# A change to a kernel

A Trainium2 kernel in Tile. Each change is traced through the code before it is run; then its result is given, and at the end why.

## The inputs

From the reference program:

~~~python
D_MODEL = 1024
BATCH = 1
SEQ = 256
DEPTH = 2
GRID_W = 64
CTX_LEN = 256
EPS = 1e-6
N_MOD = 6
SSD_HEADS = 16
SSD_HEAD_DIM = 64
SSD_INNER = SSD_HEADS * SSD_HEAD_DIM
SSD_GROUPS = 4
SSD_STATE = 128
SSD_CONV = 5
SSD_CHUNK = 128
SSD_BC = SSD_GROUPS * SSD_STATE
SSD_CONV_DIM = SSD_INNER + 2 * SSD_BC
SSD_STATE_COLS = SSD_CONV_DIM + 2 * SSD_HEADS
CF_CH = 1024
CF_KERNEL = 31
AB_IN = SSD_INNER + SSD_STATE_COLS + 2 * CF_CH
AB_OUT = SSD_INNER + CF_CH
HG_HEADS = 8
HG_DK = 128
HG_DV = D_MODEL // HG_HEADS
HG_KEY = HG_HEADS * HG_DK
HG_VAL = HG_HEADS * HG_DV
HG_CHUNK = 64
HG_IN = HG_KEY + 2 * HG_VAL + 2 * HG_KEY
N_EXPERTS = 16
N_EXPERT_GROUPS = 4
EXPERTS_PER_GROUP = N_EXPERTS // N_EXPERT_GROUPS
TOP_K = 2
D_EXPERT = 512
N_EVEN = (DEPTH + 1) // 2
N_ODD = DEPTH // 2
ROPE_THETA = 10000.0
NORM_EPS = 1e-6
NEG_INF = -1e30
TINY = 1e-30
D_FF = 2816
Q_BLOCK = 128
MLA_HEADS = 8
MLA_NOPE = 64
MLA_ROPE = 32
MLA_V = 64
MLA_Q_LORA = 256
MLA_KV_LORA = 128
GLA_HEADS = 4
def setup_inputs(seed=0):
    out = dict(first_inputs(seed))
    for name, value in second_inputs(seed + 1).items():
        if name != "x":
            out[name + "_2"] = value
    return out
def setup_inputs(seed=0):
    import zlib
    import numpy as np
    out = dict(_drawn_inputs(seed))
    spreads = {}
    factors = {'hg_lb': 4.181,
     'ffn_norm_2': 3.403,
     'mix_norm_2': 3.073,
     'mla_q_norm_2': 8.0,
     'mla_kv_norm_2': 8.0,
     'gla_b_a_2': 3.239,
     'gla_out_norm_2': 7.05,
     'nsa_pos_k_2': 8.0,
     'final_norm_2': 8.039,
     'nsa_pos_v_2': 8.0}
    for name, (base, spread) in spreads.items():
        noise = np.random.default_rng([zlib.crc32(name.encode()), seed]).standard_normal(out[name].shape)
        drawn = base * np.exp(spread * noise) if base else spread * noise
        out[name] = jnp.asarray(drawn.astype(out[name].dtype))
    for name, factor in factors.items():
        out[name] = (out[name] * factor).astype(out[name].dtype)
    return out
~~~

## The kernel

This version passes the check below. Parts that the changes do not touch are left out, as marked.

~~~python
from contextlib import ExitStack, contextmanager
from itertools import chain
import numpy as np
import concourse.bass as bass
import concourse.tile as tile
from concourse import mybir
import concourse._compat as _compat
def _quiet(msg, *args, **kwargs):
    pass
_compat.warn_once_per_call_stack = _quiet
_compat.log.warn_once_per_call_stack = _quiet
FT = mybir.dt.float32
FR = mybir.dt.float32r
I32 = mybir.dt.int32
AX = mybir.AxisListType
AF = mybir.ActivationFunctionType
OP = mybir.AluOpType
P = 128
D = 1024
# ... lines 20 to 26 stand in the diff
W0 = (1, 4)
SP_l0 = LD_l0 = 3000
SP_m0 = LD_m0 = 3000
SP_hg = LD_hg = 3000
# ... lines 31 to 41 left out
AFTER = 4
HALF = 5
RAW = 2
# ... lines 45 to 61 left out
                           for k0, nk, c0, cn in units])
def cols(v):
    v = np.asarray(v)
    return np.ascontiguousarray(np.moveaxis(v.reshape(*v.shape[:-1], -1, P), -1, 0))
# ... lines 66 to 73 stand in the diff
AHEAD = 1
HEAD = 0
BETWEEN = 1
FROM = 16
TAPS = (0, 0, 0, 0, 0, 0, 0, 0)
def ab_columns():
    at = {"c": 0, "b": 2048, "x": 1024, "t": 3072, "z": 0}
    out = []
    for n in AB:
        a = at[n]
        if n == "c":
            out += [(4128 + a, P), (3104 + a, P)]
            at[n] += P
        else:
            out += [(a, 32 if n == "t" else 256)]
            at[n] += 256
# ... lines 90 to 95 left out
ABIN = plan(1024, [(0, 512)] + running([32 if n == "t" else 256 for n in AB])[2:])
# ... lines 97 to 110 left out
VECS = dict(
    mod_b=(2, 6, KT), norm_mix_g=(2, KT), norm_ffn_g=(2, KT), c_sel=(8,), cf_dw_w=(8, 31), cf_dw_b=(8,), ssd_conv_w=(16, 5), ssd_conv_b=(16,),
    ssd_a_log=(32,), ssd_dt_bias=(32,), ssd_d=(8,), c_rows=(44,), ssd_norm_g=(8,), cf_ln_g=(8,), cf_ln_b=(8,), router_w=(KT, 32), router_b=(16,), c_quarters=(16,),
    c_slots=(P,), c_small=(24,), hg_lb=(2, KT), hg_norm_g=(1,), ffn_norm=(4, KT), mix_norm=(2, KT), c_freq=(48,), gla_b_a=(2,), gla_out_norm=(1,),
    mla_q_norm=(2,), mla_kv_norm=(1,), c_ends=(2, 15), nsa_pos_k=(16,), nsa_pos_v=(16,), nsa_ck_w2=(64,), nsa_cv_w2=(64,))
class Rows:
    def __init__(self, S, n, w, dt=FT, page=None):
        self.w, self.per = w, 1024 // w
        self.pages = [(page or S.page)(dt) for _ in range(-(-n // self.per))]
    def __getitem__(self, i):
        j = i % self.per * self.w
        return self.pages[i // self.per][:, j:j + self.w]
    def span(self, i, n):
        j = i % self.per * self.w
        return self.pages[i // self.per][:, j:j + n * self.w].rearrange("p (n w) -> p n w", n=n)
class Ctx:
    def __init__(self, ctx, tc, A):
# ... lines 128 to 130 left out
        self.raw = self.pool("raw", RAW, ctx)
        self.held = self.pool("held", 4, ctx)
        self.hl = self.pages = self.more = None
        self.turns = self.extra = 0
        self.first = ()
        self.dram_pool = self.pool("dram", 1, ctx, space=bass.MemoryType.DRAM)
        self.filler = iter(())
        self.vecs = self.const.tile([P, sum(int(np.prod(v)) for v in VECS.values())], FT, name="vecs")
        self.squares = self.const.tile([P, 7, P], FT, name="squares")
        self.ident, self.upto, self.past, self.before, self.onward = (self.squares[:, i] for i in range(5))
# ... lines 141 to 150 left out
    def stage(self, name, pages, raw=0, hl=4, banks=(8,)):
        with ExitStack() as st:
            self.split, self.ahead_of = globals()["SP_" + name], globals()["LD_" + name]
            self.banks = [self.pool(name + "ps", n, st, space=bass.MemoryType.PSUM, reuse_waits="tile") for n in banks]
            self.pages = self.work(name + "pg", st, pages)
            self.hl = self.work(name + "hl", st, hl) if hl else None
# ... lines 157 to 167 stand in the diff
        self.n += 1
        return f"{s}{self.n}"
    def bank(self, i=0):
        return self.banks[i].tile([P, 512], FT, name=self.name("ps"), tag="ps")
# ... lines 172 to 174 left out
        return self.held.tile([P, 1024], dt, name=self.name("x"), tag="x")
# ... lines 176 to 180 left out
    def vec(self, name):
        at = 0
        for n, shape in VECS.items():
            w = int(np.prod(shape))
            if n == name:
                v = self.vecs[:, at:at + w]
                return v.rearrange("p (a b) -> p a b", a=shape[0]) if len(shape) == 2 else v.rearrange(
                    "p (a b c) -> p a b c", a=shape[0], b=shape[1]) if len(shape) == 3 else v
            at += w
# ... lines 190 to 192 left out
    def fill(self, n=1):
        for _ in range(n):
            next(self.filler, None)
    def weights(self, name, units, base=0):
        return Weights(self, self.A[name], units, base)
# ... lines 198 to 203 left out
        V = self.nc.vector
        V.tensor_scalar(y.bitcast(I32), m.bitcast(I32), -0.5, 0x5f3759df, op0=OP.mult, op1=OP.add)
        for _ in range(n):
# ... lines 207 to 218 left out
    def rstd(self, pool, xs, width=D, room=None, late=False):
        n = len(xs)
        nc, V = self.nc, self.nc.vector
# ... lines 222 to 226 left out
        for i, t in [(i, t) for t in range(n) for i in range(2)] if late else [(i, t) for i in range(2) for t in range(n)]:
            nc.scalar.activation((room or self.page)()[:, :512], xs[t][:, i * 512:i * 512 + 512], AF.Square, scale=1.0 / 32, accum_out=s[:, i, t:t + 1])
# ... lines 229 to 234 left out
        V.tensor_scalar(m4, m, 0.25, None, op0=OP.mult)
        V.tensor_scalar(m16, m, 0.0625, None, op0=OP.mult)
        for to, w, a, b in ((u, m, y, y), (y, m4, u, u), (u, m16, y, m)):
            for t in range(2):
                V.tensor_scalar(z[:, t:t + 1], a[:, t:t + 1], w[:, t:t + 1], a[:, t:t + 1], op0=OP.mult, op1=OP.mult)
            if b is m:
# ... lines 241 to 246 left out
    def summed(self, ps, room):
        out = room()
        self.nc.scalar.activation(out, ps, AF.Copy)
        return out
    def rstd_cols(self, w, sums, scale, of=0):
        ps = self.bank(of)
        for t in range(4):
            self.nc.tensor.matmul(ps[:, t:t + 1], sums[:, t * P:(t + 1) * P], self.quad, start=True, stop=True)
# ... lines 255 to 258 left out
    def normed(self, xs, w, room=None):
        r = self.rstd(w, xs, room=room)
# ... lines 261 to 269 left out
    def turn(self, xn, segs, hi, lo, full=None, of=0):
        nc = self.nc
        T = P * len(xn)
        tmp = None
        for k in range(xn[0].shape[1] // P):
# ... lines 275 to 277 left out
            if segs[0][3] is None and full is None:
# ... lines 279 to 285 left out
            if full is not None:
# ... lines 287 to 298 left out
            if hi is not None:
# ... lines 300 to 307 left out
    def spread(self, col, of=0):
# ... lines 309 to 314 left out
                nc.vector.tensor_scalar(d, self.ident, col[:, 4 * q + k:4 * q + k + 1], None, op0=OP.mult)
                nc.tensor.matmul(ps[:, k * P:(k + 1) * P], self.ones, d, start=True, stop=True)
            nc.scalar.activation(out[:, q * 512:(q + 1) * 512], ps, AF.Copy)
        return out
# ... lines 319 to 332 stand in the diff
            self.loaded.append(raw)
    def whole(self):
        if not self.loaded:
            self.load()
        return self.loaded.pop(0)
    def paged(self):
        S = self.S
        with S.tc.high_priority(offset=PRIO):
# ... lines 341 to 344 left out
        self.at += 1
        return out
    def parts(self):
        S, nc = self.S, self.S.nc
        for k0, nk, c0, cn in self.units:
            if not self.loaded:
                self.load()
            raw = self.loaded.pop(0)
            step = max(1, 1024 // cn)
            for q in range(0, nk, step):
                m = min(step, nk - q)
                with ExitStack() as st:
# ... lines 357 to 361 left out
                    r = raw[:, q * cn:(q + m) * cn]
# ... lines 363 to 366 left out
    def __next__(self):
        return next(self.steps)
    def __iter__(self):
        return self.steps
def collect(W, n):
    k = 0
    while k < n:
        u, h, l = next(W)
# ... lines 375 to 377 left out
def along(S, W, hT, tiles, n=KT, cn=512, of=0):
# ... lines 379 to 384 left out
def across(S, W, hT, v, pairs=2):
    n = v.stop - v.start
    for _ in range(pairs):
# ... lines 388 to 390 left out
        for k, wh, wl in collect(W, KT):
            for f in range(2):
                fs = slice(f * P, (f + 1) * P)
                S.mm3(out[f], (wh[:, fs], wl[:, fs]), (hT[0][k][:, v], hT[1][k][:, v]), k == 0 and f % per == 0,
                      k == KT - 1 and f % per == per - 1)
        yield from out
def conditions(S):
    nc = S.nc
    cs = S.load("c2", [P, 2, KT])
    S.cond = S.const.tile([P, KT, 32], FT, name="cond")
    nc.vector.memset(S.cond, 0.0)
    nc.scalar.activation(S.cond[:, :, 0:2], cs.rearrange("p c k -> p k c"), AF.Silu)
    S.sel, S.quarters = S.vec("c_sel"), S.vec("c_quarters")
    S.mcol = [S.const.tile([P, 6, KT, 2], FT, name=f"mcol{l}") for l in range(2)]
    S.mod_b = S.vec("mod_b")
def first_parts(S, W, k, half, pages):
    nc = S.nc
    ps = S.bank(FPB)
    for kk in range(KT):
        j = kk % 4 * 32
        nc.tensor.matmul(ps[j:j + 32, :256], S.cond[:, kk], pages[kk // 4][:, kk % 4 * 256:kk % 4 * 256 + 256], start=kk < 4, stop=kk >= 4)
    rows = half()[:, :256]
# ... lines 413 to 419 left out
def modulation(S, l, W, of):
    nc = S.nc
    for g in range(0 if l else 1, 3):
        ps = S.bank(of)
        for k in range(KT):
            w = W.whole()
            for j in range(4):
                nc.tensor.matmul(ps[32 * j:32 * j + 32], S.cond[:, k], w[:, j * 512:j * 512 + 512], start=k == 0, stop=k == KT - 1)
            if k < KT - 1:
                yield
        rows = S.page()[:, :512]
        nc.scalar.activation(rows, ps, AF.Copy)
        pc = S.bank(of)
        for f in range(4):
            nc.tensor.matmul(pc[:, 8 * f:8 * f + 8], rows[:, f * P:(f + 1) * P], S.sel, start=True, stop=True)
        split = lambda v: v.rearrange("p i (h f) -> p (i h) f", h=2)
        two = slice(2 * g, 2 * g + 2)
        nc.vector.tensor_tensor(S.mcol[l][:, two].rearrange("p i (h f) c -> p (i h) f c", h=2),
                                pc[:, :32].rearrange("p (f j c) -> p j f c", f=4, j=4),
                                split(S.mod_b[:, l, two])[:, :, :, None].to_broadcast([P, 4, 4, 2]), op=OP.add)
        yield
def part(S, l, i):
    return S.mcol[l][:, PART.index(i)]
def affine(S, l, scale, shift, g):
    t = S.const.tile([P, 2, 2, KT], FT, name=S.name("sc"))
# ... lines 445 to 448 left out
def project(S, name, oT, xin, out, m2):
    nc = S.nc
    nt = len(out)
    W = S.weights(name, OUT)
    halves = slice(0, 512), slice(512, 1024)
    with ExitStack() as st:
        w = S.work("out", st)
        banks = [[S.bank() for _ in range(nt)] for _ in halves]
        for k0 in (0, 4):
            for v, row in zip(halves, banks):
                for k, wh, wl in collect(W, 4):
                    for t in range(nt):
                        tv = slice(t * P, (t + 1) * P)
                        S.mm3(row[t], (oT[0][k0 + k][:, tv], oT[1][k0 + k][:, tv]), (wh, wl), k0 + k == 0, k0 + k == KT - 1)
                if k0 == 0:
                    continue
                for t in range(nt):
                    tmp = row[t]
                    if m2 is not None:
# ... lines 468 to 474 left out
    with S.tc.high_priority(offset=PRIO):
        for t, x in enumerate(X):
            S.nc.sync.dma_start(x, S.A["ctx" if t < 2 else "x"][t % 2 * P:t % 2 * P + P])
    return X
def even_mixer(S, l, gains, X):
    nc, V = S.nc, S.nc.vector
    st = ExitStack()
# ... lines 482 to 488 stand in the diff
            units.append(M.paged())
            if k in W0:
                W.load()
    xn = [S.page() for _ in X]
    plain = Rows(S, 8, 512)
    hT = [Rows(S, 8, 512, FR) for _ in range(2)]
    sc = S.const.tile([P, 2, KT], FT, name="sc")
    four = [S.bank() for _ in range(4)]
    with S.tc.manual_schedule(engines={nc.tensor.engine, nc.scalar.engine, V.engine}):
        r = S.rstd(w, X, room=half, late=True)
# ... lines 499 to 505 left out
        firsts = [first_parts(S, M, k, half, units[k]) for k in range(KT)]
        for k in range(KT):
# ... lines 508 to 514 left out
            if k in AT0:
                next(firsts[0])
        next(firsts[1])
        for k, wh, wl in collect(W, KT):
# ... lines 519 to 522 left out
            last = nc.scalar.activation(hT[0][k], plain[k], AF.Copy), V.tensor_sub(hT[1][k], plain[k], hT[0][k].bitcast(FT))
            for f in range(4):
                if f == BEF[k > 0]:
                    for g in firsts[k + 2:k + 3] + firsts[k + 1:k + 2]:
# ... lines 527 to 538 stand in the diff
    for i, n in enumerate(AB):
        if i == 3:
            S.first = ()
        if n == "t":
            with S.tc.high_priority(offset=RATES):
                coming = ssd_rates(S, W, hT, w, half)
# ... lines 545 to 600 stand in the diff
        v = slice(h * 512, h * 512 + 512)
        banks = along(S, W, cT, range(4))
        for t in range(4):
            a = first[t][:, v]
            V.tensor_tensor(a, a, m2[t // 2][:, v], op=OP.mult)
            V.tensor_tensor(X[t][:, v], X[t][:, v], a, op=OP.add)
        for t, b in enumerate(banks):
# ... lines 608 to 613 stand in the diff
    nc, V = S.nc, S.nc.vector
    cfw, cfb = S.vec("cf_dw_w"), S.vec("cf_dw_b")
    u = S.page()[:, :752].rearrange("p (r c) -> p r c", r=8)
    y3, gate, value = (b.rearrange("p (r c) -> p r c", r=8) for b in (y, *banks))
# ... lines 618 to 620 left out
    nc.scalar.activation(mid, gate, AF.Tanh, scale=0.5)
    V.scalar_tensor_tensor(mid, mid, 1.0, value, op0=OP.add, op1=OP.mult)
# ... lines 623 to 638 left out
    with S.tc.high_priority(offset=-LATE):
        for j in taps:
            V.scalar_tensor_tensor(y3, u[:, :, j:j + 64], cfw[:, c, j:j + 1], y3, op0=OP.mult, op1=OP.add)
def short_conv(S, b, pre, to, taps, bias):
    nc, V = S.nc, S.nc.vector
    nc.scalar.activation(pre, b, AF.Copy)
    nc.scalar.activation(to, b, AF.Identity, scale=taps[:, 2:3], bias=bias)
    pre, a = (v.rearrange("p (r c) -> p r c", r=2) for v in (pre, to))
    for j in (0, 1, 3, 4):
        d = j - 2
        o, i = slice(max(0, -d), 256 - max(0, d)), slice(max(0, d), 256 - max(0, -d))
        V.scalar_tensor_tensor(a[:, :, o], pre[:, :, i], taps[:, j:j + 1], a[:, :, o], op0=OP.mult, op1=OP.add)
    nc.scalar.activation(to, to, AF.Silu)
class Moments:
    def __init__(self, S, w, y):
        self.S, self.w, self.y, self.done = S, w, y, 0
    def square(self):
        return self.w.tile([P, 512], FT, name=self.S.name("lsq"), tag="lsq", bufs=2)
    def upto(self, n):
        S, nc, y = self.S, self.S.nc, self.y
        for k in range(self.done, n):
            if k == 0:
                self.mat = self.w.tile([P, P], FT, name="mean", bufs=1)
                self.near = self.w.tile([P, 512], FT, name="near", bufs=1)
                nc.scalar.activation(self.mat, S.ones, AF.Copy, scale=1.0 / P)
                ps = S.bank(2)
                nc.tensor.matmul(ps, self.mat, y[0], start=True, stop=True)
                nc.scalar.activation(self.near, ps, AF.Copy)
                self.ps = S.bank(2)
            with S.tc.high_priority(offset=-LATE):
                nc.vector.tensor_tensor(y[k], y[k], self.near, op=OP.subtract)
            sq = self.square()
            nc.scalar.activation(sq, y[k], AF.Square)
            for i, row in enumerate((y[k], sq)):
                j = 64 * i + k % 2 * 32
                nc.tensor.matmul(self.ps[j:j + 32], S.ones[:, :32], row, start=k < 2, stop=k >= 6)
        self.done = max(n, self.done)
    def sums(self):
        out = self.square()
        self.S.nc.scalar.activation(out, self.ps, AF.Copy)
        return out, self.square(), self.mat
def conformer_norm(S, y, w, sums, dg, mat):
    nc, V = S.nc, S.nc.vector
    lng, lnb = S.vec("cf_ln_g"), S.vec("cf_ln_b")
    V.tensor_scalar(mat[0:64], S.quad[0:64].to_broadcast([64, P]), 1.0 / D, None, op0=OP.mult)
    V.memset(mat[64:128], 0.0)
    mean = S.bank(1)
    nc.tensor.matmul(mean, mat, sums, start=True, stop=True)
    m = w.tile([P, 14], FT, name="moments", bufs=1)
    pick = m[:, 12:14]
    V.memset(pick, 0.0)
    for i in range(2):
        V.tensor_copy(pick[64 * i:64 * i + 64, i:i + 1], S.quad[64 * i:64 * i + 64])
    ps = S.bank(2)
    for t in range(4):
        nc.tensor.matmul(ps[:, 2 * t:2 * t + 2], sums[:, t * P:(t + 1) * P], pick, start=True, stop=True)
    V.tensor_scalar(m[:, 0:8].rearrange("p (i t) -> p i t", i=2), ps[:, 0:8].rearrange("p (t i) -> p i t", i=2), 1.0 / D, None, op0=OP.mult)
    V.tensor_tensor(m[:, 8:12], m[:, 0:4], m[:, 0:4], op=OP.mult)
    V.tensor_tensor(m[:, 8:12], m[:, 4:8], m[:, 8:12], op=OP.subtract)
    r = S.rsqrt(w, m[:, 8:12], 1.0, 4)
    rows = S.bank(1)
    for t in range(4):
        d = dg[:, t * P:(t + 1) * P]
        V.tensor_scalar(d, S.ident, r[:, t:t + 1], None, op0=OP.mult)
        nc.tensor.matmul(rows[:, t * P:(t + 1) * P], S.ones, d, start=True, stop=True)
    out = [Rows(S, 8, 512, FR) for _ in range(2)]
    for k in range(8):
        V.tensor_tensor(y[k], y[k], mean, op=OP.subtract)
        V.tensor_tensor(y[k], y[k], rows, op=OP.mult)
        nc.scalar.activation(y[k], y[k], AF.Silu, scale=lng[:, k:k + 1], bias=lnb[:, k:k + 1])
        nc.scalar.activation(out[0][k], y[k], AF.Copy)
        V.tensor_sub(out[1][k], y[k], out[0][k].bitcast(FT))
    return out
def log1p(S, e, q, s):
    V = S.nc.vector
    V.tensor_scalar(q, e, 2.0, None, op0=OP.add)
    V.reciprocal(q, q)
    V.tensor_tensor(s, e, q, op=OP.mult)
    V.tensor_tensor(q, s, s, op=OP.mult)
    V.tensor_scalar(e, q, 1.0 / 17, 1.0 / 15, op0=OP.mult, op1=OP.add)
    for n in (13, 11, 9, 7, 5, 3, 1):
        V.tensor_tensor(e, e, q, op=OP.mult)
        if n > 1:
            V.tensor_scalar(e, e, 1.0 / n, None, op0=OP.add)
    V.scalar_tensor_tensor(e, e, 1.0, s, op0=OP.add, op1=OP.mult)
    V.tensor_scalar(e, e, 2.0, None, op0=OP.mult)
def ssd_rates(S, W, hT, w, half):
    nc, V = S.nc, S.nc.vector
    T = lambda name: w.tile([P, 4, 32], FT, name=name, bufs=1)
    ps = S.bank(1)
    for k, wh, wl in collect(W, KT):
        S.mm3(ps[0:32], (wh, wl), (hT[0][k], hT[1][k]), k == 0, k == KT - 1)
    raw = half()[0:32]
    nc.scalar.activation(raw, ps[0:32], AF.Copy)
    ps = S.bank(1)
    for t in range(4):
        nc.tensor.matmul(ps[:, t * 32:(t + 1) * 32], raw[:, t * P:(t + 1) * P], S.ident[0:32, 0:32], start=True, stop=True)
# ... lines 736 to 738 left out
    b = S.vec("ssd_dt_bias")
    nc.scalar.activation(a, S.vec("ssd_a_log"), AF.Exp)
# ... lines 741 to 743 left out
    V.tensor_scalar(dt, dt, 0.0, None, op0=OP.max)
    log1p(S, e, q, s)
    V.tensor_tensor(dt, dt, e, op=OP.add)
    yield
    V.scalar_tensor_tensor(la, dt, -1.0, a[:, None, :].to_broadcast([P, 4, 32]), op0=OP.mult, op1=OP.mult)
    ps = S.bank(1)
    for t in range(4):
        f, r = la[:, t, 0:16], la[:, t, 16:32]
        for i, (m, v) in enumerate(((S.upto, f), (S.past, f), (S.onward, r), (S.before, r), (S.ones, f), (S.ones, r))):
# ... lines 753 to 769 left out
    ps = S.bank(1)
    for t in range(4):
        for d in range(2):
            nc.tensor.matmul(ps[:, t * P:(t + 1) * P], laz[:, d, t], (S.upto, S.onward)[d], start=d == 0, stop=False)
# ... lines 774 to 779 left out
def ssd(S, w, half, xT, bct, wd, ex, ar):
    nc, V = S.nc, S.nc.vector
    dsk = S.vec("ssd_d")
# ... lines 783 to 788 left out
    ind = S.vec("c_rows")
# ... lines 790 to 800 left out
    def turned(t):
        v = slice(t * P, (t + 1) * P)
        x, b = S.page(), half()
        for q, (rows, to) in enumerate(((xT, x[:, 0:512]), (xT, x[:, 512:]), (bct, b))):
# ... lines 805 to 809 left out
    def step(t, d):
# ... lines 811 to 818 left out
        for q in range(2):
# ... lines 820 to 825 left out
            if state[d] is None:
# ... lines 827 to 831 left out
    def tokens(t, before):
# ... lines 833 to 838 left out
        ps = S.bank(1)
        for g in range(4):
            nc.tensor.matmul(ps[:, g * P:(g + 1) * P], bct[g][:, v], bct[4 + g][:, v], start=True, stop=True)
# ... lines 842 to 845 left out
        for q in range(2):
            yb = S.bank(1)
            for g in (2 * q, 2 * q + 1):
                M = []
                for d in range(2):
# ... lines 851 to 857 left out
                    M.append(e)
                for d in range(2):
                    for r in range(4):
                        h = 4 * g + r
                        i, k = h % 2 * 64, h % 8 // 2 * P
                        nc.tensor.matmul(yb[i:i + 64, k:k + P], x[:, h * 64:h * 64 + 64], M[d][:, r], start=g % 2 == 0 and d == 0 and r < 2,
                                         stop=g % 2 == 1 and d == 1 and r >= 2, skip_group_check=True)
            y = half()
            for k in range(4):
                kv = slice(k * P, (k + 1) * P)
                V.scalar_tensor_tensor(y[:, kv], xT[4 * q + k][:, v], dsk[:, 4 * q + k:4 * q + k + 1], yb[:, kv], op0=OP.mult, op1=OP.add)
            for d in range(2):
                if before[d] is None:
                    continue
                pb, ps = S.bank(1), S.bank(1)
                for k in range(4):
                    kk = 4 * q + k
                    kv, fv = slice(k * P, (k + 1) * P), slice(kk * P, (kk + 1) * P)
                    nc.tensor.matmul(pb[:, kv], before[d][:, fv], bct[4 + kk // 2][:, v], start=True, stop=True)
# ... lines 877 to 880 left out
                if d == 0 and before[1] is not None:
                    V.tensor_tensor(y, y, off, op=OP.add)
            V.tensor_tensor(xT.span(4 * q, 2)[:, :, v], pairs(y)[:, 0:2], pairs(off)[:, 0:2], op=OP.add)
            V.tensor_tensor(xT.span(4 * q + 2, 2)[:, :, v], pairs(y)[:, 2:4], pairs(off)[:, 2:4], op=OP.add)
# ... lines 885 to 906 left out
def router_consts(S):
    S.router_w = S.vec("router_w")
    S.router_b = S.vec("router_b")
    S.slots = S.vec("c_slots")
    s = S.vec("c_small")
    S.firsts, S.ahead, S.rows1 = s[:, 0:4], s[:, 4:20].rearrange("p (i j) -> p i j", i=4), s[:, 20:24]
    S.scratch = S.dram_pool.tile([1024, D], FT, name="scratch")
# ... lines 914 to 920 left out
def route(S, w, hf, nt):
    nc, V = S.nc, S.nc.vector
    n = nt * 4
    T = lambda name, *k: w.tile([P, *k], FT, name=S.name(name), tag=name, bufs=1)
    half_b = w.tile([P, 16], FT, name="half_b", bufs=1)
    V.tensor_scalar(half_b, S.router_b, 0.5, None, op0=OP.add)
    ps = S.bank()
    for k in range(KT):
# ... lines 929 to 932 left out
    ps = S.bank()
# ... lines 934 to 946 left out
    V.tensor_reduce(gm, gs, axis=AX.X, op=OP.max)
    V.tensor_tensor(gs, gs, gm.to_broadcast([P, nt, 4]), op=OP.is_ge)
    V.tensor_tensor(gs, gs, S.firsts[:, None, :].to_broadcast([P, nt, 4]), op=OP.mult)
    V.tensor_reduce(gm, gs, axis=AX.X, op=OP.max)
    V.tensor_tensor(gs, gs, gm.to_broadcast([P, nt, 4]), op=OP.is_equal)
    more, same = T("r_more", n, 4, 4), T("r_same", n, 4, 4)
    other, own = flat[:, :, None, :].to_broadcast([P, n, 4, 4]), flat[:, :, :, None].to_broadcast([P, n, 4, 4])
    V.tensor_tensor(more, other, own, op=OP.is_gt)
    V.tensor_tensor(same, other, own, op=OP.is_equal)
    V.tensor_tensor(same, same, S.ahead[:, None].to_broadcast([P, n, 4, 4]), op=OP.mult)
    V.tensor_tensor(more, more, same, op=OP.add)
    rank = T("r_rank", nt, 4, 4)
    V.tensor_reduce(rank.rearrange("p t g i -> p (t g i)"), more.rearrange("p n i j -> p (n i) j"), axis=AX.X, op=OP.add)
    mk = T("r_mk", nt, 4, 4)
    V.tensor_scalar(mk, rank, 1.5, None, op0=OP.is_lt)
    V.tensor_tensor(mk, mk, gs[:, :, :, None].to_broadcast([P, nt, 4, 4]), op=OP.mult)
    m16, r16 = mk.rearrange("p t g i -> p t (g i)"), rank.rearrange("p t g i -> p t (g i)")
    V.scalar_tensor_tensor(sc, sc, 1.0, m16, op0=OP.add, op1=OP.mult)
    V.tensor_reduce(gm, sc, axis=AX.X, op=OP.add)
    V.reciprocal(gm, gm)
    V.tensor_tensor(sc, sc, gm.to_broadcast([P, nt, 16]), op=OP.mult)
# ... lines 968 to 977 left out
    ps = S.bank()
# ... lines 979 to 987 left out
def every_expert(S, w, hf, X, l, sc, gate):
    nt = len(X)
    nc, V = S.nc, S.nc.vector
    per = P * KT * 512
# ... lines 992 to 995 left out
    at = 0
    def load(name, e, i):
        nonlocal at
        at += 1
        to, a = parts[at % 2], S.A[name]
        nc.sync.dma_start(to, bass.AP(tensor=a.tensor, offset=a.offset + (l * 16 + e) * per + i // 2 * P * 2048 + i % 2 * 1024, ap=[[2048, P], [1, 1024]]))
        return to
    for e in range(16):
        for t0 in range(0, nt, 2):
# ... lines 1005 to 1011 left out
            for t, act in enumerate(acts):
                nc.scalar.activation(act, banks[t], AF.Silu)
                V.tensor_tensor(act, act, banks[2 + t], op=OP.mult)
            for t, act in enumerate(acts):
# ... lines 1016 to 1018 left out
                for i in range(2):
# ... lines 1020 to 1025 left out
                    V.scalar_tensor_tensor(tmp, banks[2 + i], sc[:, t0 + t, e:e + 1], gate[t0 + t][:, v], op0=OP.mult, op1=OP.mult)
                    V.tensor_tensor(X[t0 + t][:, v], X[t0 + t][:, v], tmp, op=OP.add)
def route_all(S, w, X, segs):
    nc, V = S.nc, S.nc.vector
    nt = len(X)
    xn = [y for t in range(0, nt, 2) for y in S.normed(X[t:t + 2], w)]
    hf = Rows(S, 8, nt * P)
    S.turn(xn, segs, None, None, full=hf)
    with S.tc.high_priority(offset=PRIO // 2):
# ... lines 1035 to 1053 left out
    V = S.nc.vector
# ... lines 1055 to 1063 left out
        S.tc.declare_no_dep(d.ins, o.ins, reason="rows of other tokens or choices")
# ... lines 1065 to 1075 left out
def moe_wide(S, X, segs, gates):
    nc, V = S.nc, S.nc.vector
    nt = len(X)
    rows = S.scratch[:2 * nt * P]
    with ExitStack() as st:
        w = S.work("moe", st)
        Wg, Wu, Wd = (S.weights(n, [x for _ in range(16) for x in p]) for n, p in (("moe_w_gate", EG), ("moe_w_up", EG), ("moe_w_down", ED)))
        S.fill(HEAD)
        for W in (Wg, Wu):
            W.load(2)
        gate = gates()
        _, hf, H, aux, pos, sc, count = route_all(S, w, X, segs)
        def gather(e):
# ... lines 1089 to 1091 left out
            xe = [Rows(S, 8, 256, FR) for _ in range(2)]
# ... lines 1093 to 1114 left out
        def up(xe, i):
            sv = slice(i * P, (i + 1) * P)
            gu = []
            for W in (Wg, Wu):
                b = S.bank()
                for k, wh, wl in collect(W, KT):
                    S.mm3(b, (xe[0][k][:, sv], xe[1][k][:, sv]), (wh, wl), k == 0, k == KT - 1)
                gu.append(b)
            act = w.tile([P, 512], FT, name=S.name("act"), tag="act")
            nc.scalar.activation(act, gu[0], AF.Silu)
# ... lines 1125 to 1140 left out
        S.split, keep = 0, S.split
        act = up(xe, 0)
        S.split = keep
        with tc_if(S, count, nt * P, P):
            every_expert(S, w, hf, X, 0, sc, gate)
# ... lines 1146 to 1185 left out
        for t in range(nt):
            for q in range(2):
# ... lines 1188 to 1195 left out
                V.tensor_tensor(tmp, b, gate[t][:, v], op=OP.mult)
# ... lines 1197 to 1199 left out
def moe_narrow(S, X, scale, shift, gate, beside):
    nc, V = S.nc, S.nc.vector
    nt = len(X)
    with ExitStack() as st:
        w = S.work("moe", st)
        per = P * KT * 512
        Wg, Wu, Wd = (S.weights(n, [x for _ in range(16) for x in p], 16 * per) for n, p in (("moe_w_gate", EG), ("moe_w_up", EG), ("moe_w_down", ED)))
        for W in (Wg, Wu, Wg, Wu, Wd, Wg, Wu)[:(RAW + S.extra) // 2]:
            W.load(2)
        xn, hf, _, aux, pos, sc, count = route_all(S, w, X, [(0, nt, scale, shift, None)])
        def gather(e):
# ... lines 1211 to 1214 left out
            xe = Rows(S, 8, 256)
# ... lines 1216 to 1239 left out
        sums = [[S.bank(2) for _ in range(2)] for _ in range(nt)]
        lo, hi = slice(0, 64), slice(64, 128)
        def up(xe, i):
            sv = slice(i * 64, i * 64 + 64)
            b = S.bank()
            for u in range(2):
                g, up = Wg.whole(), Wu.whole()
                for k in range(4):
                    kk = 4 * u + k
                    for r, W in ((hi, g), (lo, up)):
                        nc.tensor.matmul(b[r], xe[kk][:, sv], W[:, k * 512:k * 512 + 512], start=kk == 0, stop=kk == KT - 1)
            act = w.tile([P, 512], FT, name=S.name("act"), tag="act")
            nc.scalar.activation(act[lo], b[hi], AF.Silu)
            V.tensor_tensor(act[lo], act[lo], b[lo], op=OP.mult)
            return act
        def down(e, act, a, back):
# ... lines 1256 to 1269 left out
            for t in range(nt):
                for j in range(2):
                    for h, r in enumerate((lo, hi)):
                        nc.tensor.matmul(sums[t][h], back[r, t * P:(t + 1) * P], y[j][r], start=e + j == 0, stop=e == 15 and j == 1)
# ... lines 1274 to 1276 left out
        with tc_if(S, count, nt * P, HALF_CAP):
            every_expert(S, w, hf, X, 1, sc, gate)
            nobody(S, aux, sc)
        place, last = list(places(0, p)), iter(())
        for e in range(16):
            if e % 4 == 1 and e < 12:
                more, p = gather(e + 3)
# ... lines 1284 to 1286 left out
            if e % 4 == 3 and e < 15:
                xe = more
            new = up(xe, (e + 1) % 4) if e < 15 else None
            next(last, None)
            last = down(e, act, *place.pop(0))
            next(last)
            act = new
        next(last)
        for t in range(nt):
            for h in range(2):
                v = slice(h * 512, h * 512 + 512)
                tmp = S.page()[:, :512]
                V.tensor_tensor(tmp, sums[t][h], gate[t][:, v], op=OP.mult)
# ... lines 1300 to 1303 left out
    same = s // 64 == l // 64
# ... lines 1305 to 1307 left out
def lower_bounds(S, w):
    nc, V = S.nc, S.nc.vector
    lb = S.vec("hg_lb")
    t = w.tile([P, 4, KT], FT, name="lbt", bufs=1)
    V.tensor_tensor(t[:, 0], lb[:, 0], lb[:, 1], op=OP.max)
    V.tensor_tensor(lb, lb, t[:, 0:1].to_broadcast([P, 2, KT]), op=OP.subtract)
# ... lines 1314 to 1316 left out
    V.tensor_tensor(lb, lb, t[:, 0:1].to_broadcast([P, 2, KT]), op=OP.mult)
# ... lines 1318 to 1322 left out
def odd_mixer(S, xin, sc, sh):
    nc, V = S.nc, S.nc.vector
    st = ExitStack()
    w = S.work("hg", st)
    half = lambda dt=FT: w.tile([P, 512], dt, name=S.name("half"), tag="half", bufs=HALF_HG)
    hT = [Rows(S, 8, 512, FR) for _ in range(2)]
    S.norm_T(xin, [(0, 2, sc[:, 1], sh[:, 1], None), (2, 2, sc[:, 0], sh[:, 0], "to")], *hT)
    W = S.weights("hg_w_in", HGIN)
# ... lines 1331 to 1339 left out
    g = S.vec("hg_norm_g")
    V.tensor_scalar(g, g, 0.25, None, op0=OP.mult)
# ... lines 1342 to 1385 left out
    oT = [Rows(S, 8, 256, FR) for _ in range(2)]
    for t in range(2):
        heads_norm(S, w, o[t], 8, 0.25)
        V.tensor_tensor(o[t], o[t], sg[t], op=OP.mult)
# ... lines 1390 to 1392 left out
def heads_norm(S, w, x, n, scale=1.0):
    nc, V = S.nc, S.nc.vector
# ... lines 1395 to 1401 left out
def recurrence(S, w, half, d, h0, k, lf, q, vals, ob, one, see):
    nc, V = S.nc, S.nc.vector
# ... lines 1404 to 1428 left out
        ps = S.bank(1)
# ... lines 1430 to 1435 left out
    room = [pair[d][:, 0:256], *(pair[j][:, c:c + 256] for j, c in (((1, 0), (0, 0), (1, 256)) if d else ((0, 0), (1, 0), (0, 256))))]
    room[0] = pair[1 - d][:, 256:512]
    hv = lambda f: slice((h0 + f) * P, (h0 + f + 1) * P)
    fv = lambda f: slice(f * P, (f + 1) * P)
    for f in range(2):
        for t in range(2):
            nc.tensor.matmul(room[0][:, fv(f)], kt[0][:, (2 * f + t) * P:(2 * f + t + 1) * P], vals[t][:, hv(f)], start=t == 0, stop=t == 1)
    for n, c in enumerate(order[:3]):
        t, rows = c // 2, slice(c % 2 * 64, c % 2 * 64 + 64)
        for f in range(2):
            nc.tensor.matmul(room[1 + n][:, fv(f)], kt[1][rows, (2 * f + t) * P:(2 * f + t + 1) * P], vals[2 + t][rows, hv(f)], start=True, stop=True)
# ... lines 1447 to 1456 left out
    ps = S.bank(1)
# ... lines 1458 to 1469 left out
        t, rows = c // 2, slice(c % 2 * 64, c % 2 * 64 + 64)
# ... lines 1471 to 1480 left out
def ffn(S, xs, g, idx):
    nc, V = S.nc, S.nc.vector
# ... lines 1483 to 1486 left out
    with ExitStack() as st:
# ... lines 1488 to 1492 left out
        for c0, cn in chunks(2816):
            gate = along(S, Wg, hT, range(nt), cn=cn)
# ... lines 1495 to 1508 left out
        done = dict.fromkeys(out, 0)
# ... lines 1510 to 1522 left out
def rope_tables(S):
    nc, V = S.nc, S.nc.vector
    S.rope = {}
    pos = S.A["positions_2"]
    with ExitStack() as st:
# ... lines 1528 to 1530 left out
        at = lambda off, ap: bass.AP(tensor=pos.tensor, offset=pos.offset + off, ap=ap)
# ... lines 1532 to 1536 left out
        T = lambda name: w.tile([P, 3, 48], FT, name=name, bufs=1)
# ... lines 1538 to 1547 left out
        V.tensor_scalar(n, r, float(np.pi), None, op0=OP.is_gt)
# ... lines 1549 to 1553 left out
        S.rope = {16: (tab[:, 0, :, 0:16], tab[:, 1, :, 0:16]), 32: (tab[:, 0, :, 16:48], tab[:, 1, :, 16:48])}
def rotate(S, x, out, width, tile, tmp, rows=P):
    V = S.nc.vector
# ... lines 1557 to 1560 left out
    V.tensor_tensor(a, four(x), cos, op=OP.mult)
    V.tensor_tensor(b, four(x), sin, op=OP.mult)
# ... lines 1563 to 1572 left out
def hybrid_mixer(S, x, g, name):
    nc, V = S.nc, S.nc.vector
    st = ExitStack()
    w = S.work("hy", st)
    half = lambda dt=FT: w.tile([P, 512], dt, name=S.name("half"), tag="half", bufs=HALF_HY)
# ... lines 1578 to 1582 left out
    V.tensor_scalar(r8, rr, 0.125, None, op0=OP.mult)
    W = S.weights("hy_w_in", HYIN)
# ... lines 1585 to 1614 left out
    for t, b in enumerate(along(S, W, hT, range(2))):
        raw = half()
        nc.scalar.activation(raw, b, AF.Copy, scale=r[t])
        nc.scalar.activation(sg[t], raw, AF.Tanh, scale=0.5)
        V.scalar_tensor_tensor(sg[t], sg[t], 1.0, raw, op0=OP.add, op1=OP.mult)
    lin = next(linear)
    for _ in latent:
        pass
    go = S.vec("gla_out_norm")
    V.tensor_scalar(go, go, 0.5, None, op0=OP.mult)
    for t in range(2):
        heads_norm(S, w, lin[t], 4)
        V.tensor_tensor(lin[t], lin[t], sg[t], op=OP.mult)
    S.turn([lin[t] for t in range(2)], [(0, 2, go, None, None)], [oT[0][4 + k] for k in range(4)], [oT[1][4 + k] for k in range(4)], of=2)
    for _ in project(S, name, oT, x, x, None):
        pass
    st.close()
def linear_attention(S, w, half, qk, ha, wa, one, see):
    nc, V = S.nc, S.nc.vector
# ... lines 1634 to 1636 left out
    ps = S.bank(2)
# ... lines 1638 to 1641 left out
    ps = S.bank(2)
# ... lines 1643 to 1650 left out
    V.scalar_tensor_tensor(a, a, 0.0, e, op0=OP.min, op1=OP.subtract)
    V.tensor_tensor_scan(g, one, a, 0.0, op0=OP.mult, op1=OP.add)
# ... lines 1653 to 1660 left out
    V.tensor_tensor(kd, kd, qk[1], op=OP.mult)
    V.tensor_tensor(qa, qa, qk[0], op=OP.mult)
    V.tensor_tensor(qi, qi, qk[0], op=OP.mult)
    ps = S.bank(2)
# ... lines 1665 to 1670 left out
        rows = slice(64 * i, 64 * i + 64)
        ps = S.bank(2)
# ... lines 1673 to 1686 left out
    for c in range(4):
        t, j = c // 2, c % 2
        rows = slice(64 * j, 64 * j + 64)
# ... lines 1690 to 1697 left out
        ps = S.bank(2)
        for f in range(2):
            for i in range(2):
                h = 2 * f + i
                at = f * 256 + t * P + 64 * i
# ... lines 1703 to 1717 left out
def latent_attention(S, w, half, lat, mask, masked, eye, oT):
    nc, V = S.nc, S.nc.vector
    gq, gk = S.vec("mla_q_norm"), S.vec("mla_kv_norm")
    cT = [Rows(S, 3, 256, FR) for _ in range(2)]
# ... lines 1722 to 1725 left out
    W = S.weights("mla_w_uq", UQ)
# ... lines 1727 to 1731 left out
    W = S.weights("mla_w_ukv", UKV)
# ... lines 1733 to 1805 left out
def sparse_mixer(S, x, g, name):
    nc, V = S.nc, S.nc.vector
    st = ExitStack()
    w = S.work("nsa", st)
    half = lambda dt=FT: w.tile([P, 512], dt, name=S.name("half"), tag="half", bufs=HALF_NSA)
# ... lines 1811 to 1816 left out
    W = S.weights("nsa_w_in", NSAIN)
# ... lines 1818 to 1833 left out
    for br in range(2):
        for t, b in enumerate(along(S, W, hT, range(2))):
            raw, rot = half()[:, :256].rearrange("p (h c) -> p h c", h=4), half().rearrange("p (h d c) -> p h d c", h=4, d=2)
# ... lines 1837 to 1846 left out
    ps = S.bank()
# ... lines 1848 to 1851 left out
    ps = S.bank(1)
# ... lines 1853 to 1858 left out
        V.tensor_scalar(a, a, 0.5, 0.5, op0=OP.mult, op1=OP.add)
# ... lines 1860 to 1898 left out
        ps = S.bank(1)
# ... lines 1900 to 1978 left out
    for _ in out:
        pass
    st.close()
def compressed(S, w, half, wide):
    nc, V = S.nc, S.nc.vector
    kc = w.tile([P, 4, 15], FT, name="kc", bufs=1)
    vc = S.page().rearrange("p (g c) -> p g c", g=4)
    own = S.load("c_own", [60, 256], pool=w)
# ... lines 1987 to 1993 left out
        ps = S.bank(1)
# ... lines 1995 to 2002 left out
    ps = S.bank(1)
# ... lines 2004 to 2009 left out
    ps = S.bank(1)
# ... lines 2011 to 2021 left out
    ps = S.bank(1)
# ... lines 2023 to 2025 left out
def block_ends():
    t = np.arange(P)[:, None, None] + P * np.arange(2)[None, :, None]
    own = np.arange(60)[:, None] // 15 == np.arange(256)[None, :] // 64
    return (16 * np.arange(15) + 31 <= t).astype(np.float32), own.astype(np.float32)
def final_norm(S, xs, name, out=None):
# ... lines 2031 to 2156 left out
~~~

## The check

Each version is built for the chip and then run in the instruction-level simulator with its race detector on. The run must end, and the outputs must be finite and agree with the reference within bounds. A version can fail by a data race, a semaphore race, a deadlock, NaN or inf, wrong values, a read of memory that it has not written, or a refusal by the build. The simulator fills memory that was never written with NaN and refuses most reads of bytes that still belong to an earlier tile. Tile gives a tile its slot at its first write; tiles of one tag take their slots in the order in which the code first writes them, while other ready work may be reordered; a deadlock over slots is found when the kernel is built.

## Change 1, to the kernel above

~~~diff
--- before.py
+++ after.py
@@ -20,7 +20,7 @@
 KT = 8
 EPS = 1e-6
 PRIO = 3000
-LST = 1
+LST = OWN = 1
 FPB = 1
 AT0 = (3, 5)
 BEF = (0, 0)
@@ -66,8 +66,8 @@
 PART = (1, 0, 2, 4, 3, 5)
 MODU = plan(1024, [(c, 2048) for c in range(0, 6144, 2048)])
 MOD0 = [(0, 8, 256 * k, 256) for k in range(KT)] + MODU[KT:]
-AB = "ccccbbbbtxxxxcccczzzz"
-SCANS = (13, 14, 15, 16)
+AB = "ccbbbbtxxxxczczczczcc"
+SCANS = (11, 13, 15, 17)
 XE = 16
 REST = 6
 OUTAT = 8
@@ -157,11 +157,12 @@
             self.more, self.extra = self.work(name + "raw", st, raw) if raw else None, raw
             yield
         self.pages, self.extra = None, 0
-    def room(self):
-        i = self.turns % (RAW + self.extra)
-        self.turns += 1
-        pool = self.raw if i < RAW else self.more
-        return pool.tile([P, 2048], FT, name=self.name("raw"), tag="raw")
+    def room(self, own=None):
+        i = self.turns % (RAW + self.extra) if own is None else own
+        self.turns += own is None
+        if i < RAW:
+            return self.raw.tile([P, 2048], FT, name=self.name("raw"), tag=f"raw{i}", bufs=1)
+        return self.more.tile([P, 2048], FT, name=self.name("raw"), tag="raw")
     def work(self, name, st, bufs=2):
         return self.pool(name, bufs, st, reuse_waits="tile")
     def name(self, s):
@@ -319,14 +320,14 @@
 class Weights:
     def __init__(self, S, ap, units, base):
         self.S, self.ap, self.units, self.off = S, ap, list(units), base
-        self.loaded, self.at = [], 0
+        self.loaded, self.at, self.room = [], 0, None
         self.steps = self.parts()
     def load(self, n=1):
         S = self.S
         for k0, nk, c0, cn in self.units[self.at:self.at + n]:
             w = nk * cn
             with S.tc.high_priority(offset=S.ahead_of):
-                raw = S.room()
+                raw = S.room(self.room)
                 S.nc.sync.dma_start(raw[:, :w], bass.AP(tensor=self.ap.tensor, offset=self.ap.offset + self.off, ap=[[w, P], [1, w]]))
             self.off += P * w
             self.at += 1
@@ -482,7 +483,8 @@
     w = S.work("ab", st)
     half = lambda dt=FT: w.tile([P, 512], dt, name=S.name("half"), tag="half", bufs=HALF)
     M, W = S.weights("mod_w", MOD0), S.weights("ab_w_in", ABIN)
-    S.filler = chain(modulation(S, 0, M, 2), modulation(S, 1, S.weights("mod_w", MODU, 1024 * 6144), 0))
+    later = S.weights("mod_w", MODU, 1024 * 6144)
+    S.filler = chain(modulation(S, 0, M, 2), modulation(S, 1, later, 0))
     units = []
     with S.tc.manual_schedule(engines={nc.sync.engine}):
         for k in range(KT):
@@ -527,12 +529,14 @@
                         next(g)
                 fs = slice(f * P, (f + 1) * P)
                 S.mm3(four[f], (wh[:, fs], wl[:, fs]), (hT[0][k], hT[1][k]), k == 0, k == KT - 1)
+    if OWN:
+        W.room, M.room, later.room = 0, 1, 1
     W.load()
     S.first = last if LST else ()
     cfw, sw, sb = (S.vec(n) for n in ("cf_dw_w", "ssd_conv_w", "ssd_conv_b"))
     V.tensor_scalar(cfw, cfw, 0.5, None, op0=OP.mult)
     ycf = Rows(S, 8, 512, page=S.keep)
-    bct, xT = (Rows(S, 8, 512) for _ in range(2))
+    rows = {}
     done = dict.fromkeys(AB, 0)
     conv, scan = iter(()), None
     ln = Moments(S, w, ycf)
@@ -545,56 +549,52 @@
                 next(coming)
             continue
         banks = four[2 * i:2 * i + 2] if i < 2 else list(across(S, W, hT, slice(0, 512), 1))
+        for _ in conv:
+            pass
+        if n != "c" and n not in rows:
+            rows[n] = Rows(S, 8, 512)
         c = done[n]
         done[n] += 1 if n == "c" else 2
         if n == "c":
-            for _ in conv:
-                pass
             conv = gated_conv(S, w, banks, c, ycf[c])
             next(conv)
         elif n == "z":
-            while next(scan, None):
-                pass
             for f, b in enumerate(banks):
-                z = half()
-                nc.scalar.activation(z, b, AF.Silu)
-                V.tensor_tensor(xT[c + f], xT[c + f], z, op=OP.mult)
+                nc.scalar.activation(rows[n][c + f], b, AF.Silu)
         else:
             for f, b in enumerate(banks):
-                short_conv(S, b, half(), (bct if n == "b" else xT)[c + f], sw[:, c + f + (8 if n == "b" else 0)], sb[:, c + f + (8 if n == "b" else 0):c + f + (9 if n == "b" else 1)])
+                short_conv(S, b, half(), rows[n][c + f], sw[:, c + f + (8 if n == "b" else 0)], sb[:, c + f + (8 if n == "b" else 0):c + f + (9 if n == "b" else 1)])
         if i > 1:
             S.fill(2 if i in TWICE else 1)
-        if i >= FROM:
-            ln.upto(done["c"] - 1)
-        if i == AB.index("t") + AFTER:
+        if scan is None and min(done["b"], done["x"]) == 8:
+            xT, bct = rows["x"], rows["b"]
             scan = ssd(S, w, half, xT, bct, *next(coming))
         if i in SCANS:
             next(scan)
     for _ in conv:
         pass
     S.fill(REST)
-    ln.upto(8)
     clear(S, S.scratch)
     W = S.weights("ab_w_out", ABOUT)
-    g = S.vec("ssd_norm_g")
+    for _ in scan:
+        pass
+    gate, g = rows["z"], S.vec("ssd_norm_g")
     oT = [Rows(S, 8, 512, FR) for _ in range(2)]
+    ps = S.bank(1)
     for k in range(KT):
+        V.tensor_tensor(xT[k], xT[k], gate[k], op=OP.mult)
         nc.scalar.activation(oT[0][k], xT[k], AF.Copy, scale=g[:, k:k + 1])
         V.scalar_tensor_tensor(oT[1][k], xT[k], g[:, k:k + 1], oT[0][k].bitcast(FT), op0=OP.mult, op1=OP.subtract)
-    ps = S.bank(1)
-    for k in range(KT):
         sq = half()
         nc.scalar.activation(sq, xT[k], AF.Square)
         S.sum_in(ps, k, sq)
     r = S.rstd_cols(w, S.summed(ps, half), 1.0 / D, 1)
     first = [S.page() for _ in range(4)]
     for h in range(2):
-        if h == BETWEEN:
-            cT = conformer_norm(S, ycf, w, *ln.sums())
         for t, b in enumerate(along(S, W, oT, range(4))):
             nc.scalar.activation(first[t][:, h * 512:h * 512 + 512], b, AF.Copy, scale=r[:, t:t + 1])
-    if BETWEEN > 1:
-        cT = conformer_norm(S, ycf, w, *ln.sums())
+    ln.upto(8)
+    cT = conformer_norm(S, ycf, w, *ln.sums())
     m2 = [S.spread(part(S, l, 2)[:, :, c], 2) for c in (1, 0)]
     X = tokens(S)
     for h in range(2):
@@ -608,6 +608,7 @@
             a = first[t][:, v]
             V.tensor_tensor(a, b, m2[t // 2][:, v], op=OP.mult)
             V.tensor_tensor(X[t][:, v], X[t][:, v], a, op=OP.add)
+    later.room = None
     st.close()
     return X
 def gated_conv(S, w, banks, c, y):
~~~

### Trace

**Step 1. The diff, hunk by hunk.**
- Constants: `OWN = 1`; `AB` is reordered; `SCANS` becomes `(11, 13, 15, 17)`.
- `Ctx.room`: the shared tag `raw` of pool `raw` becomes tags `raw0` and `raw1`, `bufs=1` each; an argument `own` names one without advancing `turns`.
- `Weights`: a field `room`, passed in `load`.
- `even_mixer` head: the layer-1 modulation weights get the name `later`.
- After the first loop: `W.room, M.room, later.room = 0, 1, 1`; `bct, xT` become a dict `rows`.
- Main loop: `conv` is drained on every block but `t`, `z` goes to its own pages, the scan starts on a count, `ln.upto` leaves the loop.
- Tail: scan drain, gating, then moments and `conformer_norm` after both `along` halves.
- End: `later.room = None`.

**Step 2. Does the new `AB` still fit the packed columns?**
`"ccbbbbtxxxxczczczczcc"` has c at 0, 1, 11, 13, 15, 17, 19, 20; b at 2 to 5; t at 6; x at 7 to 10; z at 12, 14, 16, 18. That is 8 c, 4 b, 1 t, 4 x and 4 z, 21 letters as before. `ab_columns` and `ABIN` both walk `AB`, and `ABIN` replaces the first two entries by `(0, 512)`, which needs two 256-wide blocks first; they are `cc`. `four[2 * i:2 * i + 2] if i < 2` therefore gives gate/value pairs. `done` steps b, x and z by 2 up to 8, and c by 1 up to 8. The column offsets advance in the same order as `done`, so the names agree.

**Step 3. Do the raw slots close a cycle?**
Trips one and two: `W0 = (1, 4)` loads two units of 4 x 512 while `W.room` is still None, so `turns` 0 and 1 give `raw0` and `raw1`, provided no hidden earlier caller moved `turns`. Both are consumed by `collect(W, KT)` before the fields are set. The next `W.load()` takes `raw0`, whose readers stand earlier in the code.

Middle trip: `parts` loads only under `if not self.loaded`, then pops at once. The previous `raw0` tile has had its last split traced by then, since the generator advances only after its pieces. No W tile waits unread while a second W tile needs `raw0`.

M: `whole` loads and pops in one call; its four matmuls follow before the yield. The next `whole` takes `raw1` after those readers. `later` starts only when `modulation(S, 0, ...)` has ended, because of `chain`. One tile per slot is live in code order, so no slot waits on a reader that comes after its new owner.

Last trip: `ABOUT` has `room` None and rotates. `later` can hold nothing unread in its list then, as `whole` never leaves an entry. `later.room = None` returns it to rotation before `st.close()`. This part has no cycle.

**Step 4. Does the fixed rotation hurt later stages?**
A tile on a turn below `RAW` now waits for one particular predecessor in its slot. `moe_narrow` preloads two at a time, at most `RAW + S.extra` tiles for an even total. For a total of 8, the order Wg, Wu, Wg, Wu fills all turns; `up(xe, 0)` frees the first four and the next `up` the rest, and the first new load lands on the oldest turn. The stage totals stand in lines left out, and a change of modulus between stages cannot be followed there. No printed consumer frees a newer turn while needing the slot of an older unread one.

**Step 5. Who writes `rows`, and when is it first read?**
At i=2, `rows["b"]` is made and `short_conv` writes `to` by the Identity activation before its taps accumulate. At i=7 the same happens for x; at i=12 z's rows are made and written by the Silu activation. Each `Rows(S, 8, 512)` is 4 pages. At i=10 `done["x"]` becomes 8 and `done["b"]` is already 8, so `xT, bct` are bound and `ssd` is built after all sixteen rows are traced. `next(coming)` was first called at i=6 in the `t` branch, so `*next(coming)` is the second value, as before. The first `next(scan)` is at i=11, then 13, 15, 17; four advances, as the passing version made. `scan is None` prevents a second start.

**Step 6. Is the gating still the same product?**
`nc.scalar.activation(rows[n][c + f], b, AF.Silu)` reads PSUM and writes fp32 SBUF, legal for ScalarE. The multiply now reads `xT[k]` and `gate[k]` after `for _ in scan: pass`, so every `tokens` write to `xT.span` precedes it in code and Tile orders the pair. Squares are taken after the multiply too. `ps = S.bank(1)` precedes the loop, and `S.sum_in(ps, k, sq)` remains one run over k, with no other bank write between.

**Step 7. Do four more pages deadlock the page pool?**
Printed long holders during the scan: `hT` 8, `bct` 4, `xT` 4, plus the scan's own pages and one `u`. The old scan was drained at the first z, i=17, while `hT` still had readers. Now three z pages are held at the fourth `next(scan)`, and four in the drain, but the drain comes after the last `across`, so the 8 `hT` pages are no longer needed. The drain is lighter by 4; the four advances in the loop are heavier by at most 3. The tail is lighter as well: `cT` (8) formerly met `oT` (8) and `first` (4); now `conformer_norm` follows the last use of `oT`. The pool size and the scan's allocations are left out, so a residue of doubt remains here.

**Step 8. Can the drain of `conv` or the moved moments misbehave?**
Draining an exhausted iterator does nothing. After the loop the last `conv` is drained, so all `ycf` rows exist before `ln.upto(8)`. Its first trip writes `mat` and `near`, then takes `self.ps` from pool 2; `start=k < 2` and `stop=k >= 6` cover two row strips per kind. `sums` copies it before `conformer_norm` rewrites `mat`, and a write after the matmul reads is tracked. The two `lsq` slots turn over in code order. `X = tokens(S)` still follows the last use of `ycf`.

**Step 9. Fill counts.**
Fills run for 18 of the indices 2 to 20, both before and after; the gap moves from i=8 to i=6. `TWICE` is left out, so a shift by one fill cannot be excluded, nor is one shown. Layer 0 needs 16 advances, met by the plain 18, so `part(S, l, 2)` is written before `spread`.

**Step 10. Weighing.**
No printed line gives a wrong operand, an unwritten read or a slot cycle. The riskiest new access is the `gate[k]` pages held through the scan. The likeliest failure, if any, would be a deadlock over pages or raw slots found by the build. The forecast is that the version passes.

Verdict before the run: it passes the check (chance of passing: 77 in 100).

### Result

The version passed the check.

## Why change 1 passed

A near version deadlocked:

~~~text
DeadlockException: Deadlock detected!
Tile raw27_136 (needed by I-137, InstDMACopy from kernel.py::331) is waiting for a slot of tag 'raw0' of pool 'raw2' (bufs=1); all of that tag's slots are held by raw20_122.
Tile raw275_1829 (needed by I-1830, InstDMACopy from kernel.py::331) is waiting for a slot of tag 'raw1' of pool 'raw2' (bufs=1); all of that tag's slots are held by raw213_1482.
If the tiles on a line above must be live at the same time, raise bufs= for their tag or give some of them another tag.
  line 2155, in kernel: with tile.TileContext(nc) as tc:
~~~

From that version to this one:

~~~diff
--- before.py
+++ after.py
@@ -485,6 +485,4 @@
     M, W = S.weights("mod_w", MOD0), S.weights("ab_w_in", ABIN)
     later = S.weights("mod_w", MODU, 1024 * 6144)
-    if OWN:
-        W.room, M.room, later.room = 0, 1, 1
     S.filler = chain(modulation(S, 0, M, 2), modulation(S, 1, later, 0))
     units = []
@@ -532,4 +530,6 @@
                 fs = slice(f * P, (f + 1) * P)
                 S.mm3(four[f], (wh[:, fs], wl[:, fs]), (hT[0][k], hT[1][k]), k == 0, k == KT - 1)
+    if OWN:
+        W.room, M.room, later.room = 0, 1, 1
     W.load()
     S.first = last if LST else ()
~~~

The easiest place to break is the moment at which the weight streams get a fixed slot. `return self.raw.tile(... tag=f"raw{i}", bufs=1)` gives each raw tag a single buffer. In the first phase `W.load()` runs under `if k in W0` for two values of k, before `collect(W, KT)` reads either tile, so two W tiles must be live at once. Here `W.room, M.room, later.room = 0, 1, 1` stands after that loop, so `own` is None during those loads, `turns` advances, and the two tiles take different slots. Afterwards `parts` loads only when `self.loaded` is empty, and `whole` loads and pops together.

The near version sets the same line before the loop, and only this placement differs. Both early W loads then name `raw0`. The message says that `raw27_136` waits for `raw0`, held by `raw20_122`; these are likely those two tiles. The loads stand under `manual_schedule` of the sync engine, so page loads for later k queue behind the stuck one. The printed modulation work ahead of W's first reads, `firsts[0]` and `firsts[1]`, needs only pages loaded before the stuck one. More likely the tiles that `S.page()` gives afterwards, such as `xn`, cannot be written, since tiles of one tag are first written in code order, and W's reads stand behind them. The second line, `raw275_1829` behind `raw213_1482` on `raw1`, is likely a consequence. The single-buffer rule comes from the code and the message.

On a chip. No chip run of this version is shown, and a pass in the simulator leaves that open.

The trace in hindsight. Step 3 decided it: it saw that `W.room` is still None for the two early loads, that they take `raw0` and `raw1`, and that both are consumed before the fields are set. Step 10 named the `gate[k]` pages as the riskiest access, whereas the near version's run points at the slot assignment of step 3. Steps 4, 7 and 9 rested in part on left-out lines (stage totals, page pool size, `TWICE`). The pass settles for this build that the pages and raw slots suffice, and that the shifted fills leave the simulated values within bounds.

To carry over. When a weight stream is pinned to a tag with `bufs=1`, check every prefetch made before its first read: two unread tiles of that stream must not be loaded while the pin is in force if the first one's reads stand behind the second load, so check where the pin is set as well as its value.
